# Two-layer modulated trunk with sparse attention, retention and gated output projections

A Trainium2 kernel in Tile, and a series of changes to it. Each change is traced through the code, then its result is given.

The kernel runs two layers over 16 blocks of 128 channels by 512 tokens, and each projection is a `Group` whose weight chunks are loaded, split into high and low `F32R` parts and multiplied on TensorE as three products. The loop over `step` consumes the chunks of `stream`, prefetches weights through `ahead`, and interleaves generator tasks for rotary, retention and attention work. Output projections mostly use seven products per 2x2 block (`seven_chunk`); the last groups of layer 0 run plainly (`OUT`) so that layer 1 can start on the new residual. Layer 0's gate and layer 1's modulation columns come from `modgen`, which is pulled at the rates in `MODN`. Tiles live in tagged slots (`A0` to `A15`, `HP0` to `HP7`, `g`, `mw`, and four `px` and four `pj` PSUM slots), and the recorded reads and writes of each tile order the engines.

## The inputs

The reference program's inputs, by name, type and shape:

~~~text
x: float32 [1, 512, 2048]
c: float32 [1, 2048]
positions: int32 [1, 512]
rel_bias: float32 [32, 8]
norm_gain: float32 [2, 2048]
w_mod: float32 [2, 2048, 6144]
b_mod: float32 [2, 6144]
w_in: float32 [2, 2048, 7504]
q_norm_gain: float32 [2, 128]
k_norm_gain: float32 [2, 128]
ret_norm_gain: float32 [2, 1024]
w_out: float32 [2, 2048, 2048]
~~~

## The kernel

This version passes the check below. Parts that the changes do not touch are left out, as marked.

~~~python
import math
from collections import deque
from contextlib import ExitStack
import numpy as np
import concourse.bass as bass
import concourse.tile as tile
from concourse import mybir
from concourse._compat import with_exitstack
F32 = mybir.dt.float32
F32R = mybir.dt.float32r
BF = mybir.dt.bfloat16
I32 = mybir.dt.int32
AF = mybir.ActivationFunctionType
OP = mybir.AluOpType
PSUM = bass.MemoryType.PSUM
DRAM = bass.MemoryType.DRAM
AX = mybir.AxisListType
P = 128
T = 512
NB = T // P
D = 2048
KT = D // P
DEPTH = 2
HA = 8
HB = 8
N_IN = 7504
QA, KA, VA, GA, QI, KI, WI, QB, KB, VB, GB = (
    0, 1024, 1152, 1280, 2304, 3328, 3392, 3408, 4432, 5456, 6480)
EPS = 1e-6
NEG = -1e30
REPL = -3e38
TOPK = 128
TI = T - TOPK
GBUFS = 28
QC = 256
W12, W11, W22, S3, S1, S2, S4 = range(7)
SEVEN = [("P1", W11, "B11"), ("P6", S2, "T2"), ("P7", S3, "T3"), ("P5", S1, "T1"),
         ("P2", W12, "B21"), ("P4", W22, "T4"), ("P3", S4, "B22")]
BUD = 4.0
MWBUFS = 2
NW = 3
SWAP = NW % 2
MODN = [{"QK": 0.4, "QA": 1.5, "GA": 2.0, "GB": 2.625, "OUT": 2.5}, {"QK": 0.5, "GA": 1.0}]
MODSTOP = 42
RELOAD = {0: (0, 1, 2), 1: (3, 4, 5), 2: (6, 7), 3: (8, 9), 4: (10, 11)}
DEBUG = False
PLAN = [("S", 0, 0), ("E", 0, 0, 2, 0), ("S", 0, 1), ("E", 0, 0, 2, 1), ("E", 1, 0, 2),
        ("E", 2, 0, 2), ("E", 3, 0, 2), ("E", 4, 0, 3), ("E", 5, 0, 3), ("S", 1), ("E", 6, 0, 4), ("E", 7, 0, 4),
        ("E", 0, 2, 6), ("E", 1, 2, 6), ("S", 2), ("E", 2, 2, 8), ("E", 3, 2, 8), ("S", 3),
        ("S", 4), ("E", 6, 4, 12), ("E", 7, 4, 12), ("S", 5), ("E", 4, 3, 12), ("E", 5, 3, 12), ("S", 6), ("S", 7)]
NE = 8
EARLY = [max(it[3] for it in PLAN if it[0] == "E" and it[1] == i) for i in range(NE)]
FREE = (2, 3, 4)
RMOD = 4.0
RBIAS, KBIAS = 6.0, 3
REST = [(0, 2, k) for k in range(16)] + [(1, q, k) for k in range(16) for q in (0, 1)] + [(1, 2, k) for k in range(16)]
HVA = 2
M0AHEAD = 4
MX0 = 2
WA, WS, WL = 24, 4, 8
C_ID, C_C, C_CAUS, C_INV, C_THR, C_BLK, C_ONE, C_END = 0, 128, 144, 272, 273, 274, 278, 406
C_BM, C_NG, C_RG, C_QG, C_KG, C_RB, C_RS, C_TOP, C_ALL = 406, 502, 534, 550, 552, 554, 562, 570, 571
def shape_constants():
# ... lines 64 to 73 left out
    cst[:, C_THR] = -np.tile((np.array(thr, np.float64) - 0.5).astype(np.float32), 4)
# ... lines 75 to 84 left out
def laid_out(host):
    cst, dec = shape_constants()
    prm = np.zeros((P, C_ALL - C_END), np.float32)
    def put(c0, rows):
        prm[:, c0 - C_END:c0 - C_END + rows.shape[0]] = rows.T
# ... lines 90 to 96 left out
    put(C_RB, np.tile(rel, (4, 1)).T)
    put(C_RS, np.tile(np.concatenate([np.zeros_like(rel[:1]), rel[:31]]), (4, 1)).T)
    put(C_TOP, np.tile(rel[31], 16)[None])
# ... lines 100 to 104 left out
class Group:
    def __init__(self, W, cols, kper, kind, nt, act, evac, pool="pj", pre=None, post=None, name="", kr=(0, KT), t0=0):
        self.W, self.cols, self.kper, self.kind, self.nt = W, cols, kper, kind, nt
        self.act, self.evac, self.pool, self.pre, self.post, self.name = act, evac, pool, pre, post, name
# ... lines 109 to 115 left out
def hybrid_trunk(ctx, tc, xt, positions, wmod, w_in, w_out, cst_d, dec_d, out):
    nc = tc.nc
    arena = ctx.enter_context(tc.tile_pool(name="arena", bufs=1))
    ring = ctx.enter_context(tc.tile_pool(name="ring", bufs=3))
    gen = ctx.enter_context(tc.tile_pool(name="gen", bufs=GBUFS))
    small = ctx.enter_context(tc.tile_pool(name="small", bufs=1))
    psum = ctx.enter_context(tc.tile_pool(name="psum", bufs=4, space=PSUM))
    dram = ctx.enter_context(tc.tile_pool(name="dram", bufs=1, space=DRAM))
# ... lines 124 to 127 left out
    tt = nc.vector.tensor_tensor
    ts = nc.vector.tensor_scalar
    dma = nc.sync.dma_start
    adma = nc.scalar.dma_start
    def G(name, dt=F32):
        return gen.tile([P, T], dt, name=name, tag="g")
    def gen_mw(name, dt=F32):
        return gen.tile([P, D], dt, name=name, tag="mw", bufs=MWBUFS)
    def MW():
        return gen_mw("mw")
    def PX(name):
        return psum.tile([P, T], F32, name=name, tag="px")
    def PB(name):
        return psum.tile([P, T], F32, name=name, tag=("px", "pj")[SWAP])
    def A(i, name, dt=F32):
        return arena.tile([P, T], dt, name=name, tag=f"A{i}")
    def sm(name, n, tag=None, bufs=1, dt=F32):
        return small.tile([P, n], dt, name=name, tag=tag or name, bufs=bufs)
    def f(a):
        return a.bitcast(F32)
    def transposed(o, i, idn):
        nc.tensor.transpose(o, i, idn)
    cst = sm("cst", C_ALL)
    posi = gen.tile([P, T], I32, name="posi", tag="g")
    dma(cst[:, :C_CAUS], cst_d[:, :C_CAUS])
    adma(cst[:, C_CAUS:], cst_d[:, C_CAUS:])
    ident = cst[:, C_ID:C_ID + P]
# ... lines 155 to 161 left out
    xs_d = [xt.rearrange("(k p) t -> k p t", p=P), dram.tile([KT, P, T], F32, name="xs1")]
    bias_d = dram.tile([NB, P, HA, T], F32, name="bias_d")
    cs = sm("cs", KT)
    cb = sm("cb", D)
    gqk = [sm(f"gqk{l}", 1) for l in range(DEPTH)]
    def bm(l, o, n):
        return cst[:, C_BM + 3 * KT * l + o:C_BM + 3 * KT * l + o + n]
    def ng(l, o, n):
        return cst[:, C_NG + KT * l + o:C_NG + KT * l + o + n]
    MD = [sm(f"md{l}", 3 * KT) for l in range(DEPTH)]
    MB = [sm(f"mb{l}", 3 * KT) for l in range(DEPTH)]
# ... lines 173 to 177 left out
    def mod_col(l, q, k):
        n = 2 * k + q if q < 2 else 2 * KT + k
        return MD[l][:, n:n + 1]
    tasks = deque()
    flags = set()
    def spawn(g):
        tasks.append(g)
    def fill(budget):
        spent = 0.0
        for g in list(tasks):
            if spent >= budget:
                break
            while True:
                r = next(g, None)
                if r is None:
                    tasks.remove(g)
                    break
                cost, again = r
                spent += cost
                if not again or spent >= budget:
                    break
    def need(flag):
        n = 0
        while flag not in flags:
            n += 1
            assert n < 10000 and tasks, flag
            fill(1e9)
        if n:
            print("drained for", flag, n)
    stream = []
    wf, whl = {}, {}
    st = {"dma": 0, "hi": 0, "split": 0, "i": 0, "mod": 0.0, "modn": 0, "modon": False}
    seven = {}
    def seven_load(t, g, ch):
        w, col = g.W, g.cols[0][0]
        row = 2 * ch * P * D + col
        for o, at, gap in ((0, QC, P * D - QC), (2 * QC, 0, P * D + QC)):
            dma(t[:, o:o + 2 * QC].rearrange("p (b c) -> p b c", c=QC),
                bass.AP(tensor=w.tensor, offset=w.offset + row + at, ap=[[D, P], [gap, 2], [1, QC]]))
    def seven_hi(i):
        w = wf[i]
        h = ring.tile([P, 1024], F32R, name="wh", tag="wh")
        act(h[:, :3 * QC], w[:, QC:], AF.Copy)
        big = stream[i][0].l == 1
        if big:
            if "sum" not in seven:
                seven["sum"] = sm("wsum", D, tag="cb")
            o = i % 2 * 1024
            s = [seven["sum"][:, o + n * T:o + (n + 1) * T] for n in range(2)]
        else:
            s = [G(f"s{n}") for n in range(2)]
        tt(s[0].rearrange("p (b c) -> p b c", c=QC), w[:, :QC].unsqueeze(1).to_broadcast([P, 2, QC]),
           w[:, 2 * QC:].rearrange("p (b c) -> p b c", c=QC), op=OP.subtract)
        tt(s[1][:, :QC], w[:, 2 * QC:3 * QC], s[0][:, QC:], op=OP.subtract)
        tt(s[1][:, QC:], w[:, QC:2 * QC], s[1][:, :QC], op=OP.subtract)
        if i % 3 < 2:
            t = gen_mw("ws", F32R)
            hl = [(t[:, n * T:(n + 1) * T], t[:, 1024 + n * T:1024 + (n + 1) * T]) for n in range(2)]
        else:
            hl = [(G("wsh", F32R), G("wsl", F32R)) for n in range(2)]
        pieces = [(sh, sl, v) for (sh, sl), v in zip(hl, s)]
        if big and i % 3 < 2:
            pieces = [(t[:, :1024], t[:, 1024:], seven["sum"][:, o:o + 1024])]
        for sh, _, v in pieces:
            act(sh, v, AF.Copy)
        whl[i] = h, pieces, hl
    def seven_lo(i):
        h, pieces, hl = whl[i]
        lo = ring.tile([P, 1024], F32R, name="wl", tag="wl")
        tt(lo[:, :3 * QC], wf.pop(i)[:, QC:], f(h[:, :3 * QC]), op=OP.subtract)
        for sh, sl, v in pieces:
            tt(sl, v, f(sh), op=OP.subtract)
        def part(q):
            if q < 3:
                return h[:, q * QC:(q + 1) * QC], lo[:, q * QC:(q + 1) * QC]
            o = (q - 3) % 2 * QC
            return tuple(v[:, o:o + QC] for v in hl[(q - 3) // 2])
        whl[i] = h, lo, part
    def load_chunk(i):
        g, ch = stream[i]
        t = G("wf") if i in FREE else ring.tile([P, 1024], F32, name="wf", tag="wf")
        if g.kind == "7":
            seven_load(t, g, ch)
            wf[i] = t
            return
        v = t[:, :g.kper * g.N].rearrange("p (k n) -> p k n", n=g.N)
        o = 0
        for c0, w in g.cols:
            src = g.W[(g.k0 + ch * g.kper) * P:(g.k0 + (ch + 1) * g.kper) * P, c0:c0 + w]
            dma(v[:, :, o:o + w], src.rearrange("(k p) n -> p k n", p=P))
            o += w
        wf[i] = t
    def split_hi(i):
        g, ch = stream[i]
        if g.kind == "7":
            seven_hi(i)
            return
        n = g.kper * g.N
        h = G("wh", F32R) if i in FREE else ring.tile([P, 1024], F32R, name="wh", tag="wh")
        act(h[:, :n], wf[i][:, :n], AF.Copy)
        whl[i] = h
    def split_lo(i):
        g, ch = stream[i]
# ... lines 281 to 284 left out
        lo = G("wl", F32R) if i in FREE else ring.tile([P, 1024], F32R, name="wl", tag="wl")
        tt(lo[:, :n], wf.pop(i)[:, :n], f(whl[i][:, :n]), op=OP.subtract)
        whl[i] = (whl[i], lo)
    def ahead(nd, ns, nh=0):
        while st["dma"] < min(nd, len(stream)):
            load_chunk(st["dma"])
            st["dma"] += 1
        while st["hi"] < min(max(ns, nh), len(stream)):
            split_hi(st["hi"])
            st["hi"] += 1
            if st["split"] < ns:
                split_lo(st["split"])
                st["split"] += 1
        while st["split"] < min(ns, len(stream)):
            split_lo(st["split"])
            st["split"] += 1
    def step(budget=3.0, modn=2):
        i = st["i"]
        st["i"] += 1
        g, ch = stream[i]
        first, last = ch == 0, ch == g.nch - 1
        ahead(i + 5, i + 3)
        if g.pre:
            g.pre(ch)
        st["mod"] += modn
        if whl:
            state["gate"] = f(whl[max(whl)][1][:, :1])
        while st["mod"] >= 1.0:
            st["mod"] -= 1.0
            if st["modon"] or st["modn"] < 2 * MODSTOP:
                st["modn"] += 1
                if DEBUG:
                    print("mod", st["modn"], i, g.name, ch)
                next(modgen, None)
        if not last:
            fill(budget)
        g.by_ch.get(ch, chunk_mm)(i)
        if g.post:
            g.post(ch)
        if last:
            fill(budget)
            if DEBUG:
                print(i, g.name, [t.__name__ for t in tasks])
    def chunk_mm(i, only=None, late=None):
        g, ch = stream[i]
        if g.ps is None:
            g.ps = [psum.tile([P, T], F32, name=f"pj{n}", tag=g.pool) for n in range(g.nt)]
        end = only is None or only == g.kper - 1
        last = end and ch == g.nch - 1
        wh, wl = whl.pop(i) if end else whl[i]
        for n in range(g.nt):
            for kk in range(g.kper) if only is None else (only,):
                k = g.k0 + ch * g.kper + kk
                ah, al = g.act(k)
                s0, s1 = k == g.k0, k == g.k1 - 1
                if g.kind == "t":
                    o = kk * g.N + n * P
# ... lines 342 to 367 left out
    def mod_end(l, a, n):
        tt(MD[l][:, a:a + n], MD[l][:, a:a + n], MB[l][:, a:a + n], op=OP.add)
# ... lines 370 to 373 left out
    def mod0_loads(lim=None):
        while m0["load"] < len(steps0):
# ... lines 376 to 380 left out
            if lo == 0:
                keys = [("mw", m0["mw"] % MWBUFS)] + [("HP", j) for j in range(b // 4 + 1, KT // 2)]
                free = [k for k in keys if k not in m0_last or m0_last[k] < done - (b < 2 * KT - 4)]
                if not free:
                    break
                k = min(free, key=lambda k: m0_last.get(k, -1))
                if k[0] == "mw":
                    m0["mw"] += 1
                    m0_tile[b] = MW()
                else:
                    m0_tile[b] = arena.tile([P, D], F32, name="mw0", tag=f"HP{k[1]}")
                m0_last[k] = b
            dma(m0_tile[b][:, lo:hi], wmod[b][:, lo:hi])
            m0["load"] += 1
    def mod0_add():
# ... lines 396 to 398 left out
        mod_add(0, b % 2, b // 2, m0_tile[b], lo, hi)
        end = b % 2 == 1 and hi == D
        if end:
            mod_end(0, b - 1, 2)
        m0["add"] += 1
        mod0_loads()
        return b // 2, end, (hi - lo) / D
    def mod_rest():
        tiles = {}
        def load(j, lo):
            if j < len(REST) and (j < MODSTOP or st["modon"]):
                if lo == 0:
                    tiles[j] = MW()
                dma(tiles[j][:, lo:lo + D // 2], wmod[2 * KT + j][:, lo:lo + D // 2])
        def resume():
            st["modon"] = True
            for lo in (0, D // 2):
                load(MODSTOP, lo)
        state["resume"] = resume
        for j in range(MWBUFS - 1):
            for lo in (0, D // 2):
                load(j, lo)
        for j, (l, q, k) in enumerate(REST):
            for lo in (0, D // 2):
                load(j + MWBUFS - 1, lo)
                mod_add(l, q, k, tiles[j], lo, lo + D // 2)
                if lo and k == KT - 1 and q:
                    mod_end(l, *((0, 2 * KT) if q == 1 else (2 * KT, KT)))
                yield
            tiles.pop(j)
    modgen = iter(())
    def mod_on():
        state["resume"]()
        st["mod"] = -MODN[0]["OUT"]
    Hh, Hl = {}, {}
    HP = {}
    def HLT(k, name):
        if k % 2 == 0:
            HP[k // 2] = arena.tile([P, 4 * T], F32R, name=name, tag=f"HP{k // 2}")
        o = 2 * T * (k % 2)
        t = HP[k // 2][:, o:o + 2 * T]
        return t[:, :T], t[:, T:]
# ... lines 441 to 451 left out
    def put_y(k, yt):
        hh, hl = HLT(k, "y")
        act(hh, yt, AF.Copy)
        tt(hl, yt, f(hh), op=OP.subtract)
        Hh[k], Hl[k] = hh, hl
    YT = {}
    def put_seven(p, y0, y1):
        a, b = slice(0, QC), slice(QC, 2 * QC)
        hp = arena.tile([P, 4 * T], F32R, name="y", tag=f"HP{p}")
        t13, t24 = G("t13"), G("t24")
        tt(t13[:, a], y0[:, b], y0[:, a], op=OP.subtract)
        tt(t13[:, b], y0[:, b], y1[:, b], op=OP.add)
        tt(t24[:, a], y1[:, b], t13[:, a], op=OP.add)
        tt(t24[:, b], y1[:, a], t24[:, a], op=OP.subtract)
        split = [("B11", y0[:, a], hp, 0, 4 * QC), ("T1", t13[:, a], hp, QC, 5 * QC), (("B21", "B22"), y1, hp, 2 * QC, 6 * QC)]
        e3 = G("e3", F32R)
        split += [("T3", t13[:, b], e3, 0, QC)]
        names = {}
        def put(keys, src, th, oh, tl, ol):
            n = src.shape[-1]
            hi, lo = th[:, oh:oh + n], tl[:, ol:ol + n]
            act(hi, src, AF.Copy)
            tt(lo, src, f(hi), op=OP.subtract)
            for j, key in enumerate(keys):
                c = slice(j * QC, (j + 1) * QC)
                names[key] = hi[:, c], lo[:, c]
        for key, src, t, oh, ol in split:
            put((key,) if isinstance(key, str) else key, src, t, oh, t, ol)
        eh, el = A(2 * p, "eh", F32R), A(2 * p + 1, "el", F32R)
        put(("T2", "T4"), t24, eh, 0, el, 0)
        YT[p] = names
    def put_both(p, y0, y1):
        a, b = slice(0, QC), slice(QC, 2 * QC)
        t13, t24 = G("t13"), G("t24")
# ... lines 486 to 501 left out
        YT[p] = names
    def hact(k):
        return Hh[k], Hl[k]
    def add_sq(ssq, xt, k):
        if k == 0:
            act(ssq, xt, AF.Square)
        else:
            q = G("sq")
            act(q, xt, AF.Square)
            tt(ssq, ssq, q, op=OP.add)
    wz = sm("wz", P, dt=BF)
    nc.vector.memset(wz, 0.0)
    def warm(n, on=None):
        if n:
            ps = PX("pw")
            if on is not None:
                mm(ps[:, P:P + 1], ones, on, start=True, stop=True)
            for _ in range(n):
                mm(ps[:, :P], wz, wz, start=True, stop=True)
    HALF = (slice(0, T // 2), slice(T // 2, T))
    def rstd_col(pss, n, then=None, tag="px"):
# ... lines 523 to 529 left out
        for c in HALF:
            pb = psum.tile([P, T], F32, name="prb", tag=tag)[:, c]
# ... lines 532 to 535 left out
    def copy_rstd():
        state["rstd"] = G("rstd")
        for c, pb in zip(HALF, state.pop("prb")):
            act(state["rstd"][:, c], pb, AF.Copy)
    X = {}
    state = {}
    def load_x(k):
        X[k] = A(k, "xT")
        dma(X[k], xs_d[0][k])
    def row_sums(ps, q, col):
        for j in range(NB):
            mm(ps[:, col + j:col + j + 1], q[:, j * P:(j + 1) * P], ones[:, :1], start=True, stop=True)
        return col + NB
    def bcast_c(i):
        ps = PX("pc")
        for j in range(4):
            n = 4 * i + j
            mm(ps[:, j * P:(j + 1) * P], cs[:, n:n + 1].to_broadcast([P, P]), ident, start=True, stop=True)
        return ps
    def make_xr(k):
        if "prb" in state:
            for c, pb in zip(HALF, state["prb"]):
                tt(X[k][:, c], X[k][:, c], pb, op=OP.mult)
        else:
            tt(X[k], X[k], state["rstd"], op=OP.mult)
        return X[k]
# ... lines 562 to 573 left out
    def start():
# ... lines 575 to 587 left out
        def put_c(i):
            v = cb[:, i * T:(i + 1) * T]
            if i % 2:
                nc.vector.tensor_copy(v, pc[i])
            else:
                act(v, pc[i], AF.Copy)
# ... lines 594 to 596 left out
        def get_ind(u):
            ind[u] = indicators(*UNITS[u])
        def begin(u):
            pend.append(unit_mm(*UNITS[u], ind[u]))
        def flush(n=0):
            while len(pend) > n:
                unit_end(*pend.pop(0))
        pss = psum.tile([P, T], F32, name="prs", tag="pj")
# ... lines 605 to 633 left out
        def get_xr(k):
            if k < KT and k not in xr:
                xr[k] = make_xr(k)
# ... lines 637 to 705 left out
        spawn(bias)
    def pre_l1(ch):
        for k in (2 * ch + 4, 2 * ch + 5):
            if 6 <= k < KT:
                make_h(1, k, X[k], state["rstd"])
        if ch == 7:
            X.clear()
    hp = {}
    def make_hh(k, hf):
        c = HALF[hf]
        if not hf:
            hp[k] = G("u")
            Hh[k], Hl[k] = HLT(k, "h")
        u = hp[k] if not hf else hp.pop(k)
        stt(u[:, c], X[k][:, c], mod_col(1, 1, k), state["prb"][hf], op0=OP.mult, op1=OP.mult)
        act(Hh[k][:, c], u[:, c], AF.Identity, bias=mod_col(1, 0, k))
        stt(Hl[k][:, c], u[:, c], mod_col(1, 0, k), f(Hh[k][:, c]), op0=OP.add, op1=OP.subtract)
    def s_halves(i):
        g = stream[i][0]
        w = [whl.pop(i + d) for d in range(3)]
        g.ps = [psum.tile([P, T], F32, name=f"pj{n}", tag=g.pool) for n in range(g.nt)]
# ... lines 727 to 797 left out
    UNITS = [(3, 0), (3, 1)]
    NEU = len(UNITS)
    UNITS += [(j, q) for j in range(NB) for q in range(8) if (j, q) not in UNITS]
    def indicators(j, q, tile_=None):
        w = P * (j + 1)
        ind = []
        for i in range(2):
            t = gen.tile([P, 2 * T], BF, name="ind", tag="g") if tile_ is None else tile_[:, 2 * T * i:2 * T * (i + 1)]
# ... lines 806 to 823 left out
        def store():
            (dma if st["i"] else nc.gpsimd.dma_start)(out=bias_d[j].rearrange("(q r) h s -> q (r h) s", q=8)[q][:, :w], in_=bt[:, :w])
        stores.append(store)
    def bias_tables():
        todo = deque(UNITS[NEU:])
        def take(n):
            units = [todo.popleft() for _ in range(min(n, len(todo)))]
            t = gen.tile([P, 8 * T], BF, name="ind", tag="mw", bufs=MWBUFS) if n > 1 and units else None
            return [(*u, indicators(*u, t and t[:, 4 * T * m:4 * T * (m + 1)])) for m, u in enumerate(units)]
# ... lines 833 to 849 left out
    def layer(l):
        W_in, W_out = w_in[l], w_out[l]
        first = l == 0
        L = {}
        def evac_s(j, ps):
            if j == 0:
                L["VH"], L["VL"] = G("vah", F32R), G("val", F32R)
# ... lines 857 to 901 left out
        SAB = {}
        def evac_qi(base):
            def ev(n, ps):
                nt = base + n
                sa = A(2 * nt, "sa", F32R)[:, :TI]
                sb = A(2 * nt + 1, "sb", F32R)[:, :TI]
                ps = ps[:, :TI]
                act(sa[0:64], ps[0:64], AF.Copy)
                act(sb[64:128], ps[64:128], AF.Copy)
                tt(sa[64:128], ps[0:64], f(sa[0:64]), op=OP.subtract)
                tt(sb[0:64], ps[64:128], f(sb[64:128]), op=OP.subtract)
                SAB[nt] = (sa, sb)
                spawn(idx_task(nt))
# ... lines 915 to 954 left out
        def evac_vb(half):
            def ev(j, ps):
                m = sm("vm", 4, bufs=2 * NB)
                t = G("vc")
                for n in range(4):
                    act(t[:, n * P:(n + 1) * P], ps[:, n * P:(n + 1) * P], AF.Copy, accum_out=m[:, n:n + 1])
                ts(m, m, -1.0 / P, None, op0=OP.mult)
                vc[half, j] = t, m
            return ev
        def evac_qk(g):
            got = {}
            def ev(n, ps):
                if n == 0 and first:
                    need("rot")
                if n == 0 and g == 0:
                    need(("idx", l))
                b = A(2 * n, "rb_")
                t = A(8 + 2 * g + n, "ra_") if 2 * g + n < 8 else G("ra_")
                act(b[0:64], ps[64:128], AF.Copy)
                act(b[64:128], ps[0:64], AF.Copy)
                tt(t, ps, tab["cos"], op=OP.mult)
                got[n] = (b, t)
                if n == 3:
                    spawn(rot_task(g, got))
            return ev
# ... lines 980 to 995 left out
        def ret_task(h, q, k):
# ... lines 997 to 1010 left out
            S = {}
# ... lines 1012 to 1018 left out
            def split(ps, d, width):
                s, sh, sl = G("s"), G("sh", F32R), G("sl", F32R)
                tt(s[:, :width], ps[:, :width], d[:, :width], op=OP.mult)
                act(sh[:, :width], s[:, :width], AF.Copy)
                tt(sl[:, :width], s[:, :width], f(sh[:, :width]), op=OP.subtract)
                return sh, sl
# ... lines 1025 to 1068 left out
        Y = {}
        def evac_qa(g):
            got = {}
            def ev(j, ps):
                if j == 0:
                    need(("sc", l, HB - 1))
                    got["ss"] = sm("ssq4", 4 * NB, bufs=2)
                q = got[j] = G("qtok")
                act(q, ps, AF.Copy)
                scr = G("qsq")
                for n in range(4):
                    act(scr[:, :P], ps[:, n * P:(n + 1) * P], AF.Square,
                        accum_out=got["ss"][:, 4 * j + n:4 * j + n + 1])
                if j == NB - 1:
                    spawn(rq_task(g, got))
            return ev
# ... lines 1085 to 1108 left out
        def att_task(h, qh, ql):
# ... lines 1110 to 1129 left out
            def soft(j, ps, o):
                t, bo = bt[j]
                w = P * (j + 1)
                v = t[:, bo:bo + w]
                mx, su = sm("mx", 1, bufs=6), sm("su", 1, bufs=6)
                tt(v, ps[:, o:o + w], v, op=OP.add)
                nc.vector.tensor_tensor_reduce(v, v, L["mask"][j][:, :w], scale=1.0, scalar=-3e38,
                                               op0=OP.add, op1=OP.max, accum_out=mx)
                ts(mx, mx, -1.0, None, op0=OP.mult)
                act(v, v, AF.Exp, bias=mx, accum_out=su)
                nc.vector.reciprocal(su, su)
                Lt[j] = (v, su)
            ps = PX("plg")
            logits(ps, 0, 0)
# ... lines 1144 to 1150 left out
            ps = PX("plg")
            logits(ps, 0, 3)
            soft(3, ps, 0)
            flags.add(("att1", l, h))
            for j in range(NB):
                v, su = Lt[j]
                act(v, v, AF.Copy, scale=su)
            yield 2.2, False
            if h % 2 == 0:
                pairs[h + 1] = Lt
                return
            both = (pairs.pop(h), Lt)
            PT = {}
            for n, parts in enumerate((((0, 0), (0, 1)), ((0, 2), (0, 3)), ((1, 2), (1, 3)), ((2, 2), (2, 3)), ((1, 1), (3, 3)))):
                ps = PX("ptr")
                hi, lo = G("pth", F32R), G("ptl", F32R)
                for m, (kt_, j) in enumerate(parts):
                    PT[kt_, j] = (hi, lo, 2 * P * m)
                    for e in range(2):
                        o = 2 * P * m + P * e
                        transposed(ps[:, o:o + P], both[e][j][0][:, kt_ * P:(kt_ + 1) * P], ident)
                act(hi, ps, AF.Copy)
                tt(lo, ps, f(hi), op=OP.subtract)
                if n == 2:
                    yield 2.1, False
            yield 1.4, False
            ps = [PX("patt"), PX("patt")]
            for half, j0, n in ((0, 0, 2), (0, 1, 1), (1, 0, 2), (1, 1, 2), (1, 2, 2), (1, 3, 1)):
                hi, lo, o = PT[j0, max(2 * half, j0)]
                vb = slice(j0 * P, (j0 + 1) * P)
                dst = ps[half][:, T - 2 * P * n:]
                i = slice(o, o + 2 * P * n)
                last = j0 == 2 * half + 1
                mm(dst, L["VH"][:, vb], hi[:, i], start=j0 == 0, stop=False)
                mm(dst, L["VH"][:, vb], lo[:, i], start=False, stop=False)
                mm(dst, L["VL"][:, vb], hi[:, i], start=False, stop=last)
            for e in range(2):
                y = A(h - 1 + e, "att")
                for half in range(2):
                    act(y[:, 2 * P * half:2 * P * (half + 1)].rearrange("p (b q) -> p b q", q=P),
                        ps[half].rearrange("p (b e q) -> p e b q", e=2, q=P)[:, e], AF.Copy)
                Y[h - 1 + e] = y
                flags.add(("att", l, h - 1 + e))
            yield 0.0, False
        def evac_g(base):
            def ev(n, ps):
                k = base + n
                need(("att", l, k) if k < 8 else ("ret", l, k - 8))
                s = G("silu")
                act(s, ps, AF.Silu)
                tt(Y[k], Y[k], s, op=OP.mult)
            return ev
        def post_seven(ch):
            for p in (ch - 1,) if 0 < ch < 7 else (6, 7) if ch == 7 else ():
                (put_both if first else put_seven)(p, Y.pop(2 * p), Y.pop(2 * p + 1))
        def seven_chunk(i):
            g, ch = stream[i]
            if g.ps is None:
                g.ps = {}
                for n, (prod, _, _) in enumerate(SEVEN):
                    t = psum.tile([P, T], F32, name="p7", tag="px" if n < 4 else "pj")
                    own = g.end and prod == "P3"
                    u = psum.tile([P, T], F32, name="p7", tag="pj") if own else t
                    g.ps[prod] = t, [t[:, :QC], u[:, :QC] if own else t[:, QC:]], own
            chs = range(ch, min(ch + 2, g.nch)) if g.end and ch == g.nch - 2 else range(ch, ch + 1)
            parts = [whl.pop(i + d)[2] for d in range(len(chs))]
            last = chs[-1] == g.nch - 1
            for prod, q, b in SEVEN:
                for m in range(2):
                    _, dst, own = g.ps[prod]
                    c = slice(m * P, (m + 1) * P)
                    for part, k in zip(parts, chs):
                        (wh, wl), (bh, bl) = part(q), YT[k][b]
                        stop = k == g.nch - 1 and (own or m == 1)
                        mm(dst[m], wh[:, c], bh, start=k == 0 and (own or m == 0), stop=False)
                        mm(dst[m], wh[:, c], bl, start=False, stop=False)
                        mm(dst[m], wl[:, c], bh, start=False, stop=stop)
                    if last and own:
                        seven_fin(g, prod, m)
                if last:
                    if prod in g.fin and not own:
                        for m in range(2):
                            seven_fin(g, prod, m)
                    seven_out(g, prod)
            if last:
                g.ps = None
        res = {}
        def xs_of(d, g, i, t):
            k = 4 * g.idx + 2 * i
            return d[k:k + 2, :, t * QC:(t + 1) * QC].rearrange("k p c -> p k c")
        def halves(v):
            return v.rearrange("p (k c) -> p k c", c=QC)
        outv = xs_d[1] if first else out.rearrange("(k p) t -> k p t", p=P)
        sq_todo = deque()
        def squares():
            while sq_todo:
                t, v = sq_todo.popleft()
                c = HALF[t]
                if not ss:
                    ss["t"] = G("ssq")
                s = ss["t"][:, c]
                if t not in ss:
                    ss[t] = True
                    act(s, v[:, :QC], AF.Square)
                    parts = (1,)
                else:
                    parts = (0, 1)
                q = G("sq")
                o = QC * parts[0]
                act(q[:, o:], v[:, o:], AF.Square)
                for m in parts:
                    tt(s, s, q[:, m * QC:(m + 1) * QC], op=OP.add)
        def pre_seven(g):
            def pre(ch):
                if ch == 2:
                    squares()
                if ch == g.nch - 3:
                    for i, t in ((0, 0), (0, 1), (1, 0), (1, 1)) if g.end else ((0, 1),):
                        res[i, t] = G("xr")
                        dma(halves(res[i, t]), xs_of(xs_d[l], g, i, t))
            return pre
        def gated(g, i, v):
            for m in range(2):
                c = slice(m * QC, (m + 1) * QC)
                act(v[:, c], v[:, c], AF.Copy, scale=mod_col(l, 2, 4 * g.idx + 2 * i + m))
# ... lines 1276 to 1285 left out
        def seven_base(g, prod, i, t, v):
            gated(g, i, v)
            r = res.pop((i, t))
            tt(r, r, v, op=OP.add)
            g.fin[prod] = i, t, r
# ... lines 1291 to 1298 left out
        def seven_out(g, prod):
# ... lines 1300 to 1311 left out
            elif prod == "P5":
                tt(u["2"], ps, u["2"], op=OP.add)
                v = G("uc")
                tt(v, ps, u["3"], op=OP.add)
                seven_base(g, "P3", 0, 1, u.pop("2"))
                if g.end:
                    seven_base(g, "P4", 1, 0, u.pop("3"))
                seven_put(g, 1, 1, v)
            elif prod not in g.fin:
                i, v = (0, u.pop("1")) if prod == "P2" else (1, u.pop("3"))
                tt(v, ps, v, op=OP.add)
                seven_put(g, i, 0, v)
        xr = {}
        ss = {}
        def pre_out(g):
            def pre(ch):
                if ch == 0:
                    for n in range(4):
                        t = G("xr")
                        dma(t, xs_d[l][4 * g + n])
                        xr[4 * g + n] = t
                    if g == NW:
                        mod_on()
                if g == NW:
                    if ch == 2:
                        squares()
                        if NW == 3:
                            act(sm("dummy", 1), ss["t"][:, :1], AF.Sqrt)
                    for k in RELOAD.get(ch, ()):
                        X[k] = A(k, "xn")
                        dma(X[k], xs_d[1][k])
            return pre
        def evac_out(g):
            def ev(n, ps):
                k = 4 * g + n
                X[k] = A(k, "xn")
                stt(X[k], ps, mod_col(l, 2, k), xr.pop(k), op0=OP.mult, op1=OP.add)
                if k < KT - 4:
                    add_sq(ss["t"], X[k], k)
                    if k == KT - 5:
                        act(sm("dummy", 1), ss["t"][:, :1], AF.Sqrt)
                    dma(xs_d[1][k], X[k])
            return ev
        def out_halves(i):
            g = stream[i][0]
            w = [whl.pop(i + d) for d in range(2)]
            nh = T // 2
            state["prb"] = []
            for hf, c in enumerate(HALF):
                q = [G("sq") for _ in range(2)]
                for n in range(4):
                    k = KT - 4 + n
                    ps = psum.tile([P, T], F32, name="po", tag=("px", "pj")[hf ^ SWAP])[:, :nh]
                    for kk in range(4):
                        wh, wl = w[kk // 2]
                        kt = KT - 4 + kk
                        (ah, al), o = hact(kt), kk % 2 * g.N + n * P
                        mm(ps, wh[:, o:o + P], ah[:, c], start=kk == 0, stop=False)
                        mm(ps, wh[:, o:o + P], al[:, c], start=False, stop=False)
                        mm(ps, wl[:, o:o + P], ah[:, c], start=False, stop=kk == 3)
                    t = X[k]
                    stt(t[:, c], ps, mod_col(l, 2, k), t[:, c], op0=OP.mult, op1=OP.add)
                    v = q[n // 2][:, n % 2 * nh:(n % 2 + 1) * nh]
                    act(v, t[:, c], AF.Square)
                    if n < 2:
                        tt(ss["t"][:, c], ss["t"][:, c], v, op=OP.add)
                    if hf:
                        dma(xs_d[1][k], t)
                pss, r = PB("prs"), sm("rcol2", 2, bufs=2)
                for m, v in enumerate((ss["t"][:, c], q[1][:, :nh], q[1][:, nh:])):
                    for j in range(2):
                        mm(pss[:, 2 * m + j:2 * m + j + 1], v[:, j * P:(j + 1) * P], ones[:, :1], start=True, stop=True)
                nc.vector.tensor_reduce(r, pss[:, :6].rearrange("p (k j) -> p j k", j=2), axis=AX.X, op=OP.add)
                act(r, r, AF.Sqrt, bias=eps, scale=1.0 / D)
                nc.vector.reciprocal(r, r)
                pb = PB("prb")[:, c]
                for j in range(2):
                    mm(pb[:, j * P:(j + 1) * P], r[:, j:j + 1].to_broadcast([P, P]), ident, start=True, stop=True)
                state["prb"].append(pb)
                if not hf:
                    make_hh(0, 0)
                    make_hh(1, 0)
            ss.clear()
        gs = []
        S = Group(W_in, [(KA, 256), (KI, 80)], 2, "tok", 4, hact, evac_s, pool="px" if SWAP and not first else "pj", pre=None if first else pre_l1, name="S")
        part = {}
        def keep(key, w):
            def ev(n, ps):
                t = G("part")[:, :w]
                act(t, ps[:, :w], AF.Copy)
                part[key, n] = t
            return ev
        def joined(keys, evac, w, base=0):
            def ev(n, ps):
                t = G("join")[:, :w]
                tt(t, ps[:, :w], part.pop(keys[n]), op=OP.add)
                evac(base + n, t)
            return ev
        if first:
            def more(key, w):
                def ev(n, ps):
                    t = part[key, n]
                    tt(t, ps[:, :w], t, op=OP.add)
                return ev
            made = {}
            for it in PLAN:
                only = None
                if it[0] == "S":
                    if ("S", it[1]) not in made:
                        made["S", it[1]] = len(gs)
                        gs.append((S, it[1]))
                    ids = [made["S", it[1]]]
                    only = it[2] if len(it) > 2 else None
                else:
                    _, i, a, b = it[:4]
                    only = it[4] if len(it) > 4 else None
                    if (i, a, b) not in made:
                        cols = [(QI + 256 * i, 256)] if i < 4 else [(QB + P * (i - 4), P), (KB + P * (i - 4), P)]
                        kper = next(k for k in (4, 3, 2) if (b - a) % k == 0)
                        t0 = TOPK if i < 4 else 0
                        g = Group(W_in, cols, kper, "t", 2, hact, (more if a else keep)(i, T - t0), pool="px", name="B", kr=(a, b), t0=t0)
                        made[i, a, b] = [len(gs) + ch for ch in range(g.nch)]
                        gs += [(g, ch) for ch in range(g.nch)]
                    ids = made[i, a, b]
                for i in ids:
                    g, ch = gs[i]
                    k0 = g.k0 + ch * g.kper
                    n = 1 if only is not None else g.kper
                    WORK.append((i, only, k0 + (g.kper if only is None else only + 1), n * (1.85 if g is S else 1.36)))
            seq = [Group(W_in, [(QI + 512 * i, 512)], 2, "t", 4, hact,
                         joined([(2 * i, 0), (2 * i, 1), (2 * i + 1, 0), (2 * i + 1, 1)], evac_qi(4 * i), TI),
                         name="Q3", kr=(EARLY[2 * i], KT), t0=TOPK) for i in range(2)]
        else:
            seq = [S] + [Group(W_in, [(QI + 512 * g, 512)], 2, "t", 4, hact, evac_qi(4 * g), name="QI", t0=TOPK)
                         for g in range(2)]
        seq += [Group(W_in, [(VB + 512 * g, 512)], 2, "tok", 4, hact, evac_vb(g), name="VB") for g in range(2)]
        for g in range(4):
            cols = [(QB + 256 * g, 256), (KB + 256 * g, 256)]
            if first and 4 + 2 * g < NE:
                keys = [(4 + 2 * g, 0), (5 + 2 * g, 0), (4 + 2 * g, 1), (5 + 2 * g, 1)]
                seq.append(Group(W_in, cols, 2, "t", 4, hact, joined(keys, evac_qk(g), T), name="QK",
                                 kr=(EARLY[4 + 2 * g], KT)))
            else:
                seq.append(Group(W_in, cols, 2, "t", 4, hact, evac_qk(g), name="QK"))
        seq += [Group(W_in, [(QA + 512 * g, 512)], 2, "tok", 4, hact, evac_qa(g), name="QA") for g in range(2)]
        seq += [Group(W_in, [(GA + 512 * g, 512)], 2, "t", 4, hact, evac_g(4 * g), name="GA") for g in range(2)]
        seq += [Group(W_in, [(GB + 512 * g, 512)], 2, "t", 4, hact, evac_g(8 + 4 * g),
                      post=post_seven if g == 1 else None, name=("GB", "GB1")[g]) for g in range(2)]
        for n in range(NW if first else 4):
            g = Group(W_out, [(512 * n, 512)], 2, "7", 4, hact, None, name="O7")
            g.by_ch = {ch: seven_chunk for ch in range(g.nch)}
            if n == 3:
                g.by_ch[g.nch - 1] = lambda i: None
            g.pre = pre_seven(g)
            g.idx, g.end, g.u, g.fin, g.l = n, n == 3, {}, {}, l
            seq.append(g)
        if first:
            seq += [Group(W_out, [(512 * g, 512)], 2, "t", 4, hact, evac_out(g), pool="px", pre=pre_out(g), name="OUT")
                    for g in range(NW, 3)]
            seq += [Group(W_out, [(1536, 512)], 2, "t", 4, hact, evac_out(3), pool=("pj", "px")[SWAP], pre=pre_out(3), name="OUT", kr=(0, KT - 4)),
                    Group(W_out, [(1536, 512)], 2, "t", 4, hact, None, name="OUT", kr=(KT - 4, KT))]
            seq[-1].by_ch = {0: out_halves, 1: lambda i: None}
        else:
            S.by_ch = {0: s_halves, 1: lambda i: None, 2: lambda i: None}
        for g in seq:
            gs += [(g, ch) for ch in range(g.nch)]
        return gs
    n0 = None
    WORK = []
    for l in range(DEPTH):
        gs = layer(l)
        stream.extend(gs)
        if l == 0:
            n0, NS = len(gs), max(w[0] for w in WORK) + 1
    with tc.manual_schedule():
        start()
    modgen = mod_rest()
    for i in range(NS, len(stream)):
        step(BUD, MODN[i >= n0].get(stream[i][0].name, 0) if not n0 - MX0 <= i < n0 else 0)
    while tasks:
        fill(1e9)
_INS = ["x", "c", "positions", "rel_bias", "norm_gain", "w_mod", "b_mod", "w_in",
        "q_norm_gain", "k_norm_gain", "ret_norm_gain", "w_out"]
def kernel(**inputs):
# ... lines 1496 to 1499 left out
    for name, a in laid_out({n: np.ascontiguousarray(inputs[n]) for n in _INS}).items():
        arrays[f"in_{name}_dram"] = a
        args.append(nc.dram_tensor(f"in_{name}_dram", a.shape, mybir.dt.from_np(a.dtype),
                                   kind="ExternalInput").ap())
    args.append(nc.dram_tensor("out_0_dram", (D, T), F32, kind="ExternalOutput").ap())
# ... lines 1505 to 1509 left out
~~~

## The check

Each version is built for the chip and then run in the instruction-level simulator with its race detector on. The run must end, and the outputs must be finite and agree with the reference within bounds. A version can fail by a data race (a PSUM bank conflict among them), a semaphore race, a deadlock, NaN or inf, wrong values, a read of memory that it has not written, or a refusal by the build. The simulator fills memory that was never written with NaN and refuses most reads of bytes that still belong to an earlier tile. Tile gives a tile its slot at its first write; tiles of one tag take their slots in the order in which the code first writes them, while other ready work may be reordered; a deadlock over slots is found when the kernel is built.

## Change 1, to the kernel above

~~~diff
--- before.py
+++ after.py
@@ -40,7 +40,7 @@
 MWBUFS = 2
 NW = 3
 SWAP = NW % 2
-MODN = [{"QK": 0.4, "QA": 1.5, "GA": 2.0, "GB": 2.625, "OUT": 2.5}, {"QK": 0.5, "GA": 1.0}]
+MODN = [{"QK2": 0.25, "QK3": 1.0, "QA": 1.25, "GA0": 1.25, "GA1": 2.625, "GB0": 2.875, "OUT": 2.5}, {**{f"QK{g}": 0.5 for g in range(4)}, "GA0": 1.0, "GA1": 1.0}]
 MODSTOP = 42
 RELOAD = {0: (0, 1, 2), 1: (3, 4, 5), 2: (6, 7), 3: (8, 9), 4: (10, 11)}
 DEBUG = False
@@ -311,11 +311,7 @@
             state["gate"] = f(whl[max(whl)][1][:, :1])
         while st["mod"] >= 1.0:
             st["mod"] -= 1.0
-            if st["modon"] or st["modn"] < 2 * MODSTOP:
-                st["modn"] += 1
-                if DEBUG:
-                    print("mod", st["modn"], i, g.name, ch)
-                next(modgen, None)
+            next(modgen, None)
         if not last:
             fill(budget)
         g.by_ch.get(ch, chunk_mm)(i)
@@ -406,7 +402,7 @@
     def mod_rest():
         tiles = {}
         def load(j, lo):
-            if j < len(REST) and (j < MODSTOP or st["modon"]):
+            if j < len(REST):
                 if lo == 0:
                     tiles[j] = MW()
                 dma(tiles[j][:, lo:lo + D // 2], wmod[2 * KT + j][:, lo:lo + D // 2])
@@ -1449,14 +1445,14 @@
             cols = [(QB + 256 * g, 256), (KB + 256 * g, 256)]
             if first and 4 + 2 * g < NE:
                 keys = [(4 + 2 * g, 0), (5 + 2 * g, 0), (4 + 2 * g, 1), (5 + 2 * g, 1)]
-                seq.append(Group(W_in, cols, 2, "t", 4, hact, joined(keys, evac_qk(g), T), name="QK",
+                seq.append(Group(W_in, cols, 2, "t", 4, hact, joined(keys, evac_qk(g), T), name=f"QK{g}",
                                  kr=(EARLY[4 + 2 * g], KT)))
             else:
-                seq.append(Group(W_in, cols, 2, "t", 4, hact, evac_qk(g), name="QK"))
+                seq.append(Group(W_in, cols, 2, "t", 4, hact, evac_qk(g), name=f"QK{g}"))
         seq += [Group(W_in, [(QA + 512 * g, 512)], 2, "tok", 4, hact, evac_qa(g), name="QA") for g in range(2)]
-        seq += [Group(W_in, [(GA + 512 * g, 512)], 2, "t", 4, hact, evac_g(4 * g), name="GA") for g in range(2)]
+        seq += [Group(W_in, [(GA + 512 * g, 512)], 2, "t", 4, hact, evac_g(4 * g), name=f"GA{g}") for g in range(2)]
         seq += [Group(W_in, [(GB + 512 * g, 512)], 2, "t", 4, hact, evac_g(8 + 4 * g),
-                      post=post_seven if g == 1 else None, name=("GB", "GB1")[g]) for g in range(2)]
+                      post=post_seven if g == 1 else None, name=f"GB{g}") for g in range(2)]
         for n in range(NW if first else 4):
             g = Group(W_out, [(512 * n, 512)], 2, "7", 4, hact, None, name="O7")
             g.by_ch = {ch: seven_chunk for ch in range(g.nch)}
~~~

Group names gain indices with a matching `MODN`, and the `MODSTOP` guards in `step` and `mod_rest`'s `load` are removed, while `resume` stays. Two things are to be checked: whether tile `MODSTOP`, reachable by both `load` and `resume`, leaves the two `mw` slots usable by `seven_hi`, and whether the renamed groups still pull `modgen` through `mod_end` for layer 1's shift and scale before `make_hh`.

The rates before `OUT` give 8 × 0.25 = 2 pulls in `QK2`, 8 in `QK3`, 20 in `QA`, 10 in `GA0`, 21 in `GA1` and 23 in `GB0`. All are exact in binary, and their sum is 84. Pulls 83 and 84 process tile 41 and let `load` fill tile 42; `GB1` and `O7` have no rate. `resume` later assigns a new `MW()` to `tiles[42]`, so the first copy has two DMA writes and no reader. Its slot is free when those DMAs end, and tile 41's slot after its last `mod_add`. `seven_hi` first runs in `GB1`, so both `mw` slots come to it without waiting on anything later. The second copy is first written after every `ws` tile of layer 0.

`mod_on` sets `st["mod"]` to -2.5, so the six `OUT` chunks make 0, 2, 3, 2, 3 and 2 pulls, together 12. Pull 96 is the second half of `REST[47]`, `(1, 1, 15)`, and runs `mod_end(1, 0, 32)` one step before `out_halves` calls `make_hh`. Layer 1's `QK0` to `QK3`, `GA0` and `GA1` add 16 + 16 pulls, which reach 128 and finish its gate.

Verdict: it passes the check.

Result: the version passed the check.

## Change 2, on top of change 1

~~~diff
--- before.py
+++ after.py
@@ -311,7 +311,11 @@
             state["gate"] = f(whl[max(whl)][1][:, :1])
         while st["mod"] >= 1.0:
             st["mod"] -= 1.0
-            next(modgen, None)
+            if st["modon"] or st["modn"] < 2 * MODSTOP:
+                st["modn"] += 1
+                if DEBUG:
+                    print("mod", st["modn"], i, g.name, ch)
+                next(modgen, None)
         if not last:
             fill(budget)
         g.by_ch.get(ch, chunk_mm)(i)
@@ -402,7 +406,7 @@
     def mod_rest():
         tiles = {}
         def load(j, lo):
-            if j < len(REST):
+            if j < len(REST) and (j < MODSTOP or st["modon"]):
                 if lo == 0:
                     tiles[j] = MW()
                 dma(tiles[j][:, lo:lo + D // 2], wmod[2 * KT + j][:, lo:lo + D // 2])
@@ -1150,7 +1154,7 @@
             flags.add(("att1", l, h))
             for j in range(NB):
                 v, su = Lt[j]
-                act(v, v, AF.Copy, scale=su)
+                ts(v, v, su, None, op0=OP.mult)
             yield 2.2, False
             if h % 2 == 0:
                 pairs[h + 1] = Lt
@@ -1198,7 +1202,7 @@
             return ev
         def post_seven(ch):
             for p in (ch - 1,) if 0 < ch < 7 else (6, 7) if ch == 7 else ():
-                (put_both if first else put_seven)(p, Y.pop(2 * p), Y.pop(2 * p + 1))
+                put_seven(p, Y.pop(2 * p), Y.pop(2 * p + 1))
         def seven_chunk(i):
             g, ch = stream[i]
             if g.ps is None:
~~~

The `MODSTOP` guards return, the softmax scaling moves to a VectorE `ts`, and `post_seven` calls `put_seven` in both layers. Two things are to be checked: whether `modgen` has made exactly `2 * MODSTOP` pulls when `mod_on` calls `resume`, and whether `Hh` and `Hl` hold live splits of the gated `Y` when layer 0's `OUT` groups read them through `hact`.

The rates of the version it starts from give 2 + 8 + 20 + 10 + 21 + 23 = 84 pulls before `OUT`, exactly `2 * MODSTOP`. `load(42, ...)` is refused at pulls 83 and 84, and `resume` fills tile 42 once. `ts` is ordered by its reads of `v` and `su` and takes no slot.

`put_seven` ends in `YT[p] = names` and assigns neither `Hh` nor `Hl`. `hact(k)` therefore still returns the activation splits that the projections read, kept in `HP{k // 2}`. Layer 0's `OUT` chunks read `hact(0)` to `hact(11)` and `out_halves` reads `hact(12)` to `hact(15)`, so each of those tiles has readers after `O7`.

The circle: `act(hi, src, AF.Copy)` into the new `y` tile needs the only `HP0` slot. The old tile keeps it until `OUT` chunk 0 has multiplied. That chunk's accumulators are `px` tiles, first written after the four `px` tiles `p7` of each `O7` group. The first of those products, `P1`, reads `YT[0]["B11"]`, which lies in the unwritten `y`. `OUT` would also multiply `W_out` by the wrong operand, but the build stops first.

Verdict: it deadlocks.

Result: the version deadlocked.

~~~text
DeadlockException: Deadlock detected!
Tile y_7475 (needed by I-7483, InstActivation from kernel.py::473) is waiting for a slot of tag 'HP0' of pool 'arena' (bufs=1); all of that tag's slots are held by h_367.
Tile y_7525 (needed by I-7533, InstActivation from kernel.py::473) is waiting for a slot of tag 'HP1' of pool 'arena' (bufs=1); all of that tag's slots are held by h_508.
Tile y_7575 (needed by I-7583, InstActivation from kernel.py::473) is waiting for a slot of tag 'HP2' of pool 'arena' (bufs=1); all of that tag's slots are held by h_705.
Tile y_7626 (needed by I-7634, InstActivation from kernel.py::473) is waiting for a slot of tag 'HP3' of pool 'arena' (bufs=1); all of that tag's slots are held by h_896.
[cut]
~~~

## Change 3, to the kernel above

This one passes the check and is taken as given; later changes start from it.

~~~diff
--- before.py
+++ after.py
@@ -1330,27 +1330,19 @@
                         t = G("xr")
                         dma(t, xs_d[l][4 * g + n])
                         xr[4 * g + n] = t
-                    if g == NW:
-                        mod_on()
-                if g == NW:
-                    if ch == 2:
-                        squares()
-                        if NW == 3:
-                            act(sm("dummy", 1), ss["t"][:, :1], AF.Sqrt)
-                    for k in RELOAD.get(ch, ()):
-                        X[k] = A(k, "xn")
-                        dma(X[k], xs_d[1][k])
+                    mod_on()
+                if ch == 2:
+                    squares()
+                    act(sm("dummy", 1), ss["t"][:, :1], AF.Sqrt)
+                for k in RELOAD.get(ch, ()):
+                    X[k] = A(k, "xn")
+                    dma(X[k], xs_d[1][k])
             return pre
         def evac_out(g):
             def ev(n, ps):
                 k = 4 * g + n
                 X[k] = A(k, "xn")
                 stt(X[k], ps, mod_col(l, 2, k), xr.pop(k), op0=OP.mult, op1=OP.add)
-                if k < KT - 4:
-                    add_sq(ss["t"], X[k], k)
-                    if k == KT - 5:
-                        act(sm("dummy", 1), ss["t"][:, :1], AF.Sqrt)
-                    dma(xs_d[1][k], X[k])
             return ev
         def out_halves(i):
             g = stream[i][0]
@@ -1361,7 +1353,7 @@
                 q = [G("sq") for _ in range(2)]
                 for n in range(4):
                     k = KT - 4 + n
-                    ps = psum.tile([P, T], F32, name="po", tag=("px", "pj")[hf ^ SWAP])[:, :nh]
+                    ps = psum.tile([P, T], F32, name="po", tag=("pj", "px")[hf])[:, :nh]
                     for kk in range(4):
                         wh, wl = w[kk // 2]
                         kt = KT - 4 + kk
~~~

## Change 4, on top of change 3

~~~diff
--- before.py
+++ after.py
@@ -38,9 +38,7 @@
          ("P2", W12, "B21"), ("P4", W22, "T4"), ("P3", S4, "B22")]
 BUD = 4.0
 MWBUFS = 2
-NW = 3
-SWAP = NW % 2
-MODN = [{"QK": 0.4, "QA": 1.5, "GA": 2.0, "GB": 2.625, "OUT": 2.5}, {"QK": 0.5, "GA": 1.0}]
+MODN = [{"QK": 0.625, "QA": 1.0, "GA": 1.75, "GB": 2.5, "OUT": 2.4}, {"QK": 0.5, "GA": 1.0}]
 MODSTOP = 42
 RELOAD = {0: (0, 1, 2), 1: (3, 4, 5), 2: (6, 7), 3: (8, 9), 4: (10, 11)}
 DEBUG = False
@@ -137,8 +135,8 @@
         return gen_mw("mw")
     def PX(name):
         return psum.tile([P, T], F32, name=name, tag="px")
-    def PB(name):
-        return psum.tile([P, T], F32, name=name, tag=("px", "pj")[SWAP])
+    def PJ(name):
+        return psum.tile([P, T], F32, name=name, tag="pj")
     def A(i, name, dt=F32):
         return arena.tile([P, T], dt, name=name, tag=f"A{i}")
     def sm(name, n, tag=None, bufs=1, dt=F32):
@@ -207,7 +205,6 @@
     stream = []
     wf, whl = {}, {}
     st = {"dma": 0, "hi": 0, "split": 0, "i": 0, "mod": 0.0, "modn": 0, "modon": False}
-    seven = {}
     def seven_load(t, g, ch):
         w, col = g.W, g.cols[0][0]
         row = 2 * ch * P * D + col
@@ -218,31 +215,22 @@
         w = wf[i]
         h = ring.tile([P, 1024], F32R, name="wh", tag="wh")
         act(h[:, :3 * QC], w[:, QC:], AF.Copy)
-        big = stream[i][0].l == 1
-        if big:
-            if "sum" not in seven:
-                seven["sum"] = sm("wsum", D, tag="cb")
-            o = i % 2 * 1024
-            s = [seven["sum"][:, o + n * T:o + (n + 1) * T] for n in range(2)]
-        else:
-            s = [G(f"s{n}") for n in range(2)]
-        tt(s[0].rearrange("p (b c) -> p b c", c=QC), w[:, :QC].unsqueeze(1).to_broadcast([P, 2, QC]),
-           w[:, 2 * QC:].rearrange("p (b c) -> p b c", c=QC), op=OP.subtract)
-        tt(s[1][:, :QC], w[:, 2 * QC:3 * QC], s[0][:, QC:], op=OP.subtract)
-        tt(s[1][:, QC:], w[:, QC:2 * QC], s[1][:, :QC], op=OP.subtract)
         if i % 3 < 2:
             t = gen_mw("ws", F32R)
-            hl = [(t[:, n * T:(n + 1) * T], t[:, 1024 + n * T:1024 + (n + 1) * T]) for n in range(2)]
+            pieces = [(t[:, n * T:(n + 1) * T], t[:, 1024 + n * T:1024 + (n + 1) * T], slice(n * T, (n + 1) * T)) for n in range(2)]
         else:
-            hl = [(G("wsh", F32R), G("wsl", F32R)) for n in range(2)]
-        pieces = [(sh, sl, v) for (sh, sl), v in zip(hl, s)]
-        if big and i % 3 < 2:
-            pieces = [(t[:, :1024], t[:, 1024:], seven["sum"][:, o:o + 1024])]
+            pieces = [(G("wsh", F32R), G("wsl", F32R), slice(n * T, (n + 1) * T)) for n in range(2)]
+        s0, s1 = sums = G("s0"), G("s1")
+        tt(s0.rearrange("p (b c) -> p b c", c=QC), w[:, :QC].unsqueeze(1).to_broadcast([P, 2, QC]),
+           w[:, 2 * QC:].rearrange("p (b c) -> p b c", c=QC), op=OP.subtract)
+        tt(s1[:, :QC], w[:, 2 * QC:3 * QC], s0[:, QC:], op=OP.subtract)
+        tt(s1[:, QC:], w[:, QC:2 * QC], s1[:, :QC], op=OP.subtract)
+        pieces = [(sh, sl, sums[c.start // T]) for sh, sl, c in pieces]
         for sh, _, v in pieces:
             act(sh, v, AF.Copy)
-        whl[i] = h, pieces, hl
+        whl[i] = h, pieces
     def seven_lo(i):
-        h, pieces, hl = whl[i]
+        h, pieces = whl[i]
         lo = ring.tile([P, 1024], F32R, name="wl", tag="wl")
         tt(lo[:, :3 * QC], wf.pop(i)[:, QC:], f(h[:, :3 * QC]), op=OP.subtract)
         for sh, sl, v in pieces:
@@ -250,8 +238,9 @@
         def part(q):
             if q < 3:
                 return h[:, q * QC:(q + 1) * QC], lo[:, q * QC:(q + 1) * QC]
+            sh, sl, _ = pieces[(q - 3) // 2]
             o = (q - 3) % 2 * QC
-            return tuple(v[:, o:o + QC] for v in hl[(q - 3) // 2])
+            return sh[:, o:o + QC], sl[:, o:o + QC]
         whl[i] = h, lo, part
     def load_chunk(i):
         g, ch = stream[i]
@@ -1369,14 +1358,14 @@
                         tt(ss["t"][:, c], ss["t"][:, c], v, op=OP.add)
                     if hf:
                         dma(xs_d[1][k], t)
-                pss, r = PB("prs"), sm("rcol2", 2, bufs=2)
+                pss, r = PJ("prs"), sm("rcol2", 2, bufs=2)
                 for m, v in enumerate((ss["t"][:, c], q[1][:, :nh], q[1][:, nh:])):
                     for j in range(2):
                         mm(pss[:, 2 * m + j:2 * m + j + 1], v[:, j * P:(j + 1) * P], ones[:, :1], start=True, stop=True)
                 nc.vector.tensor_reduce(r, pss[:, :6].rearrange("p (k j) -> p j k", j=2), axis=AX.X, op=OP.add)
                 act(r, r, AF.Sqrt, bias=eps, scale=1.0 / D)
                 nc.vector.reciprocal(r, r)
-                pb = PB("prb")[:, c]
+                pb = PJ("prb")[:, c]
                 for j in range(2):
                     mm(pb[:, j * P:(j + 1) * P], r[:, j:j + 1].to_broadcast([P, P]), ident, start=True, stop=True)
                 state["prb"].append(pb)
@@ -1385,7 +1374,7 @@
                     make_hh(1, 0)
             ss.clear()
         gs = []
-        S = Group(W_in, [(KA, 256), (KI, 80)], 2, "tok", 4, hact, evac_s, pool="px" if SWAP and not first else "pj", pre=None if first else pre_l1, name="S")
+        S = Group(W_in, [(KA, 256), (KI, 80)], 2, "tok", 4, hact, evac_s, pool="pj" if first else "px", pre=None if first else pre_l1, name="S")
         part = {}
         def keep(key, w):
             def ev(n, ps):
@@ -1449,18 +1438,16 @@
         seq += [Group(W_in, [(GA + 512 * g, 512)], 2, "t", 4, hact, evac_g(4 * g), name="GA") for g in range(2)]
         seq += [Group(W_in, [(GB + 512 * g, 512)], 2, "t", 4, hact, evac_g(8 + 4 * g),
                       post=post_seven if g == 1 else None, name=("GB", "GB1")[g]) for g in range(2)]
-        for n in range(NW if first else 4):
+        for n in range(3 if first else 4):
             g = Group(W_out, [(512 * n, 512)], 2, "7", 4, hact, None, name="O7")
             g.by_ch = {ch: seven_chunk for ch in range(g.nch)}
             if n == 3:
                 g.by_ch[g.nch - 1] = lambda i: None
             g.pre = pre_seven(g)
-            g.idx, g.end, g.u, g.fin, g.l = n, n == 3, {}, {}, l
+            g.idx, g.end, g.u, g.fin = n, n == 3, {}, {}
             seq.append(g)
         if first:
-            seq += [Group(W_out, [(512 * g, 512)], 2, "t", 4, hact, evac_out(g), pool="px", pre=pre_out(g), name="OUT")
-                    for g in range(NW, 3)]
-            seq += [Group(W_out, [(1536, 512)], 2, "t", 4, hact, evac_out(3), pool=("pj", "px")[SWAP], pre=pre_out(3), name="OUT", kr=(0, KT - 4)),
+            seq += [Group(W_out, [(1536, 512)], 2, "t", 4, hact, evac_out(3), pool="px", pre=pre_out(3), name="OUT", kr=(0, KT - 4)),
                     Group(W_out, [(1536, 512)], 2, "t", 4, hact, None, name="OUT", kr=(KT - 4, KT))]
             seq[-1].by_ch = {0: out_halves, 1: lambda i: None}
         else:
~~~

`NW` and `SWAP` are folded into constants, `MODN` is retuned, and `seven_hi` takes its sums from `G` tiles in both layers instead of `wsum`. Two things are to be checked: whether layer 1's extra `s0` and `s1` tiles get `g` slots without a wait cycle, and whether `modgen` makes `2 * MODSTOP` pulls before `mod_on` and reaches layer 1's shift-and-scale `mod_end` before `make_hh`.

In `seven_hi`, `s0` and `s1` are read by `act(sh, v, AF.Copy)` and last by `tt(sl, v, f(sh), op=OP.subtract)` in `seven_lo`. `ahead` calls `split_lo` right after `split_hi` for the same chunk, and neither reader waits for the products of its own chunk. Layer 1's two extra `g` tiles are thus held only until the split of their chunk is done; layer 0 already takes them from `g` in this way.

The pulls before `mod_on` are 20 × 0.625 + 16 × 1.0 + 16 × 1.75 + 8 × 2.5 = 76.5, so 76 are made where `2 * MODSTOP` is 84. `mod_on` then sets -2.4, and `OUT` chunks 1 to 5 make 2, 2, 3, 2 and 2, the last sum being 2.9999999999999996. The count stands at 87, and `mod_end(1, 0, 32)` belongs to pull 96.

Pull 87 is the first half of `REST[43]`. Entries 44 to 47, columns 28 to 31 of `MD[1]`, have had no `mod_add` when `pre_l1` calls `make_h` for k = 14 and 15 at chunk 5 of `S`, which has no rate. The read has no earlier write to wait for. Layer 1's gate also ends incomplete, at pull 119 of 128, but is read later.

Verdict: it reads memory that it has not written, or goes out of bounds.

Result: the version read memory that it had not written, or went out of bounds.

~~~text
RuntimeError: Attempt to read data for sbuf tensor md1_90 (id: 16) accessed memory that's uninitialized
~~~
